# A change to a kernel

A Trainium2 kernel in raw Bass. Each change is traced through the code before it is run; then its result is given, and at the end why.

## The inputs

From the reference program:

~~~python
D_MODEL = 2048
BATCH = 1
SEQ = 256
DEPTH = 1
HEAD_DIM = 128
D_MIX = D_MODEL
N_MIX_HEADS = D_MIX // HEAD_DIM
RET_HEADS = N_MIX_HEADS // 4
GDN_HEADS = (N_MIX_HEADS - RET_HEADS) // 2
MOBA_HEADS = N_MIX_HEADS - RET_HEADS - GDN_HEADS
RET_W = RET_HEADS * HEAD_DIM
GDN_W = GDN_HEADS * HEAD_DIM
MOBA_W = MOBA_HEADS * HEAD_DIM
IN_WIDTH = 4 * RET_W + 4 * GDN_W + 2 * GDN_HEADS + 4 * MOBA_W
RET_CHUNK = 128
GDN_CHUNK = 64
GDN_CONV = 4
MOBA_BLOCK = 256
MOBA_TOP_K = 3
MOBA_Q_BLOCK = 64
RMS_EPS = 1e-6
kernel_name = 'hymba_style_retention_gdn_moba_block'
_drawn_inputs = setup_inputs
def setup_inputs(seed: int = 0) -> dict:
    key = jax.random.key(seed)
    ks = jax.random.split(key, 12)
    f32 = jnp.float32
    x = jax.random.normal(ks[0], (BATCH, SEQ, D_MODEL), f32)
    norm_w = 1.0 + 0.02 * jax.random.normal(ks[1], (DEPTH, D_MODEL), f32)
    w_in = jax.random.normal(ks[2], (DEPTH, D_MODEL, IN_WIDTH), f32) * D_MODEL ** -0.5
    conv_w = jax.random.normal(ks[3], (DEPTH, GDN_CONV, 3 * GDN_W), f32) * GDN_CONV ** -0.5
    a_log = jnp.log(jax.random.uniform(ks[4], (DEPTH, GDN_HEADS), f32, minval=1.0, maxval=16.0))
    dt = jnp.exp(jax.random.uniform(ks[5], (DEPTH, GDN_HEADS), f32,
                                    minval=math.log(1e-3), maxval=math.log(0.1)))
    dt_bias = dt + jnp.log(-jnp.expm1(-dt))
    ret_norm_w = 1.0 + 0.02 * jax.random.normal(ks[6], (DEPTH, RET_HEADS, HEAD_DIM), f32)
    gdn_norm_w = 1.0 + 0.02 * jax.random.normal(ks[7], (DEPTH, HEAD_DIM), f32)
    q_norm_w = 1.0 + 0.02 * jax.random.normal(ks[8], (DEPTH, HEAD_DIM), f32)
    k_norm_w = 1.0 + 0.02 * jax.random.normal(ks[9], (DEPTH, HEAD_DIM), f32)
    w_out = jax.random.normal(ks[10], (DEPTH, D_MIX, D_MODEL), f32) * D_MIX ** -0.5
    return {'x': x, 'norm_w': norm_w, 'w_in': w_in, 'conv_w': conv_w, 'a_log': a_log,
            'dt_bias': dt_bias, 'ret_norm_w': ret_norm_w, 'gdn_norm_w': gdn_norm_w,
            'q_norm_w': q_norm_w, 'k_norm_w': k_norm_w, 'w_out': w_out}
def setup_inputs(seed=0):
    import zlib
    import numpy as np
    out = dict(_drawn_inputs(seed))
    spreads = {}
    factors = {'norm_w': 3.392, 'ret_norm_w': 8.0, 'gdn_norm_w': 8.0, 'q_norm_w': 8.0, 'k_norm_w': 8.0}
    for name, (base, spread) in spreads.items():
        noise = np.random.default_rng([zlib.crc32(name.encode()), seed]).standard_normal(out[name].shape)
        drawn = base * np.exp(spread * noise) if base else spread * noise
        out[name] = jnp.asarray(drawn.astype(out[name].dtype))
    for name, factor in factors.items():
        out[name] = (out[name] * factor).astype(out[name].dtype)
    return out
~~~

## The kernel

This version passes the check below. Parts that the changes do not touch are left out, as marked.

~~~python
from contextlib import ExitStack
import numpy as np
import concourse.bass as bass
from concourse import mybir
F32 = mybir.dt.float32
F32R = mybir.dt.float32r
ALU = mybir.AluOpType
ACT = mybir.ActivationFunctionType
AX = mybir.AxisListType
P = 128
D = 2048
T = 256
C = T // P
KC = D // P
RET, GDN, MOBA = 4, 6, 6
RET_COL = 0
GDN_COL = 4 * RET * P
AB_COL = GDN_COL + 4 * GDN * P
MOBA_COL = AB_COL + 2 * GDN
AB = 2 * GDN
EPS = 1e-6
SCALE = float(P) ** -0.5
CONV = 4
PAD = CONV - 1
TK = 2
TPH = KC // TK
UPT = 4 * TK
HEADS = RET + GDN + MOBA
# ... lines 29 to 35 stand in the diff
LEVELS = 7
HALF = P // 2
HALVES = [(0, 0), (2, HALF), (1, 0), (3, HALF), (0, HALF), (2, 0), (1, HALF), (3, 0)]
K_ID, K_UP, K_ONE = 0, P, 2 * P
K_POW = 3 * P
K_FIRST = K_POW + 8
K_LEVEL = K_FIRST
K_DECAY = K_LEVEL + (LEVELS - 2) * HALF
K_DIST = K_DECAY + RET * P
K_FIRST_T = K_DIST + 3 * P
K_STACK = K_FIRST_T + HALF
K_KDEC = K_STACK + HALF
K_QDEC = K_KDEC + RET
K_COLS = K_QDEC + RET
R_NORM = 0
R_CONV = R_NORM + KC
R_RET = R_CONV + CONV * 3 * GDN
R_GDN = R_RET + RET
R_Q = R_GDN + 1
R_K = R_Q + 1
R_ROWS = R_K + 1
START = -10
U_GDN = {"gram": START, "ktr": 16, "vtok": 40, "t5": 64, "x6": 68, "y6": 72, "v0": 76, "s1": 81, "ks": 85, "v1": 90, "o": 95,
         "tr": 113}
for _l in range(1, LEVELS - 1):
    U_GDN[f"x{_l}"] = 12 * _l - 4
# ... lines 62 to 68 stand in the diff
    t = np.zeros((P, K_COLS), np.float64)
    p, c = np.arange(P)[:, None], np.arange(P)[None, :]
    t[:, K_ID:K_ID + P] = p == c
    t[:, K_UP:K_UP + P] = p <= c
    t[:, K_ONE:K_ONE + P] = 1
    c2 = np.arange(HALF)[None, :]
    for l in range(1, LEVELS - 1):
        b = 2 ** l
        t[:, K_LEVEL + (l - 1) * HALF:K_LEVEL + l * HALF] = ((p // b) % 2 == 1) & (c2 // b == p % HALF // b - 1)
    for h in range(RET):
        lg = np.log1p(-2.0 ** (-5.0 - h))
        t[:, K_DECAY + h * P:K_DECAY + (h + 1) * P] = np.where(c >= p, np.exp(np.maximum(c - p, 0) * lg), 0) * SCALE
# ... lines 81 to 89 left out
def layer(nc, x, norm_w, w_in, conv_w, a_log, dt_bias, ret_norm_w, gdn_norm_w, q_norm_w, k_norm_w, w_out,
          table, out):
    ctx = ExitStack()
    with ctx:
# ... lines 94 to 96 left out
        def S(name):
            if name not in sems:
                sems[name] = ctx.enter_context(nc.semaphore(name))
            return sems[name]
# ... lines 101 to 135 left out
        ab = sb("ab", [P, 16, C, GDN])
        wab_hi = sb("wab_hi", [P, KC, AB], F32R)
        wab_lo = sb("wab_lo", [P, KC, AB], F32R)
        bias = sb("bias", [P, 2, GDN])
# ... lines 140 to 186 left out
        def wait_used(eng, n):
# ... lines 188 to 190 left out
            elif g < HEADS and (g == 0 or q % 2):
                eng.wait_ge(S("proj_done"), 4 * g + q // 2 + 1)
            elif g < HEADS:
                eng.wait_ge(S("tile_used"), TPH - 1 + (g - 1) * TPH // 2 + q // 2 + 1)
            elif q < TPH - 1:
# ... lines 196 to 214 left out
        def _(sp):
# ... lines 216 to 218 left out
            def load(n):
# ... lines 220 to 223 left out
                elif n >= NRAW // 2:
                    sp.wait_ge(S("hT_psum"), 8)
                dst = w_raw[:, n % NRAW, :].rearrange("p (k n) -> p k n", k=TK)
                if group < HEADS:
                    kind, j = PAIRS[group // 2]
                    heads = {"gdn": GDN, "ret": RET, "moba": MOBA}[kind]
                    col = {"gdn": GDN_COL, "ret": RET_COL, "moba": MOBA_COL}[kind]
# ... lines 231 to 255 left out
            for n in range(TILES):
# ... lines 257 to 268 left out
                if n == NRAW - 1:
                    sp.dma_start(bias[:, 0, :], a_log[0:1, :].broadcast_to([P, GDN])).then_inc(S("bias_in"), 16)
                    sp.dma_start(bias[:, 1, :], dt_bias[0:1, :].broadcast_to([P, GDN])).then_inc(S("bias_in"), 16)
# ... lines 272 to 275 left out
        def _(act):
# ... lines 277 to 288 left out
            def first_tap(g, s):
                p, h = g // 2, g % 2
                j = PAIRS[p][1]
                act.wait_ge(S("evac"), 4 * g + s + 1)
                if j and s < 2:
                    act.wait_ge(S("silu_kq"), 4 * (j - 1) + 2 * h + 2)
                elif j:
                    act.wait_ge(S("silu_v"), j)
                act.activation(conv_at(h, {0: 1, 1: 0, 2: 2}[s]), raw[:, h, s, 0:T], ACT.Copy,
                               scale=pcol[:, R_CONV + s * GDN + 2 * j + h:][:, 0:1]).then_inc(S("tap"), 1)
            def send(n):
                g, c = n // 2, n % 2
                act.wait_ge(S("out_ready"), n + 1)
                act.dma_start(out[0, c * P:(c + 1) * P, g * 512:(g + 1) * 512],
                              sq[:, n % 2].rearrange("p c k t -> p (c k t)")).then_inc(S(f"out_sent{n % 2}"), 16)
            pos = [0]
            def advance(u):
                for v in range(pos[0], min(u, 64 * GROUPS)):
                    if finished(v):
# ... lines 308 to 314 stand in the diff
                    if v > 64 * HEADS and v % 64 == 0:
                        send(2 * (v // 64 - HEADS) - 2)
                        send(2 * (v // 64 - HEADS) - 1)
                pos[0] = max(pos[0], u)
            act.wait_ge(S("x0_in"), 16)
            act.activation(junk_a,
                           x_sb[:, 0, 0:1024], ACT.Square, accum_out=sm[:, 0:1]).then_inc(S("ss_act"), 1)
            act.wait_ge(S("x1_in"), 16)
            act.wait_ge(S("ss_act"), 1)
            act.activation(junk_a, x_sb[:, 1, 0:1024], ACT.Square, accum_out=sm[:, 2:3]).then_inc(S("ss_act"), 1)
            high_part(0)
            for k in range(KC):
# ... lines 327 to 337 left out
            act.activation(sm[:, 16:16 + GDN], bias[:, 0, :], ACT.Exp).then_inc(S("expa_done"), 1)
# ... lines 339 to 346 left out
            act.activation(ab[:, A_TB], mx[1][:, 0:2 * AB].rearrange("p (c h) -> p c h", c=C)[:, :, GDN:], ACT.Tanh,
# ... lines 348 to 364 left out
            def decay_exp(j):
                act.wait_ge(S("clip_done"), 4 * (j + 1))
                act.activation(ee[:, :, :], dd[:, :, :], ACT.Exp).then_inc(S("exp_decay"), 1)
            th3, cv3 = (b[:, :].rearrange("p (h s t) -> p h s t", h=2, s=3) for b in (th, cv))
            def tanh_kq(j, h):
                act.wait_ge(S("conv_kq"), 2 * j + h + 1)
                act.activation(th3[:, h, 0:2], cv3[:, h, 0:2], ACT.Tanh, scale=0.5).then_inc(S("tanh_kq"), 1)
            def square_first(j):
                act.wait_ge(S("silu_kq"), 4 * j + 2)
                act.activation(sq[:, 0], kq[:, 0], ACT.Square).then_inc(S("sq"), 1)
            def square_second(j):
                for i in range(2):
                    act.wait_ge(S("silu_kq"), 4 * j + 3 + i)
# ... lines 378 to 384 stand in the diff
                act.wait_ge(S("ktr"), j + 1)
                act.activation(ktok[:, :, :], mx[3][:, 0:2 * P].rearrange("p (h c) -> p h c", h=2), ACT.Copy).then_inc(S("ktok"), 1)
                act.wait_ge(S("conv_v"), 2 * j + 2)
                act.activation(th3[:, :, 2], cv3[:, :, 2], ACT.Tanh, scale=0.5).then_inc(S("tanh_v"), 1)
                advance(U["vtok"] + 2)
                act.wait_ge(S("vtok"), j + 1)
                act.wait_ge(S("g_scalars"), j + 1)
# ... lines 392 to 400 stand in the diff
                act.wait_ge(S("gs"), 6 * (j + 1))
                act.wait_ge(S("gtr"), j + 1)
# ... lines 403 to 410 stand in the diff
                    act.activation(v0[:, h, :], mx[3][:, h * P:(h + 1) * P], ACT.Copy,
                                   scale=sm[:, 124 + 2 * h:125 + 2 * h]).then_inc(S("v0"), 1)
                advance(U["s1"] + 1)
                act.wait_ge(S("s1_psum"), j + 1)
                act.activation(st[:, :, :], mx[1][:, 0:2 * P].rearrange("p (h c) -> p h c", h=2), ACT.Copy).then_inc(S("st"), 1)
                advance(U["v1"])
                act.wait_ge(S("v1_psum"), j + 1)
                for h in range(2):
                    act.activation(v1[:, h, :], mx[1][:, (2 + h) * P:(3 + h) * P], ACT.Copy,
                                   scale=sm[:, 125 + 2 * h:126 + 2 * h]).then_inc(S("v1"), 1)
                advance(U["o"] + 1)
# ... lines 422 to 432 stand in the diff
                act.wait_ge(S("os_full"), p + 1)
                for n in range(4):
                    act.wait_ge(S("os_sq"), 4 * p + n) if 4 * p + n else None
                    act.activation(sq_o[:, :], os_[:, n // 2, n % 2, :], ACT.Square,
                                   accum_out=sm[:, 48 + n:49 + n]).then_inc(S("os_sq"), 1)
            def mix_ret(p, j, base):
                U = {k: base + v for k, v in U_RET.items()}
                advance(U["gram"] + 2)
                act.wait_ge(S("r_vtok"), j + 1)
                act.activation(vr[:, :, :], four(mx[1][:, :]), ACT.Copy).then_inc(S("r_vr"), 1)
                for h in range(2):
                    act.activation(ktok[:, h, :], mx[2][:, h * P:(h + 1) * P], ACT.Copy,
                                   scale=cst[:, K_KDEC + 2 * j + h:K_KDEC + 2 * j + h + 1]).then_inc(S("r_ktok"), 1)
                advance(U["s1"])
                act.wait_ge(S("r_s1_psum"), j + 1)
                act.activation(st[:, :, :], mx[3][:, 0:2 * P].rearrange("p (h c) -> p h c", h=2), ACT.Copy).then_inc(S("r_st"), 1)
                advance(U["o"] - 2)
                gate_tanh(p)
                advance(U["o"] + 2)
                act.wait_ge(S("o_psum"), p + 1)
                act.activation(os_[:, :, :, :], mx[2][:, :].rearrange("p (h c e) -> p h c e", h=2, c=C), ACT.Copy).then_inc(S("os"), 1)
# ... lines 454 to 459 stand in the diff
                pr = th[:, 6 * P:12 * P].rearrange("p (h c) -> p h c", h=2)
                advance(U["nrm"])
                for h in range(2):
                    act.wait_ge(S("m_tr"), 2 * j + h + 1)
                    act.activation(sq[:, h].rearrange("p c k t -> p (c k t)"), mx[(3, 2)[h]][:, :], ACT.Square).then_inc(S("m_sq"), 1)
                act.wait_ge(S("m_vtok"), j + 1)
                act.activation(vr[:, :, :], four(mx[1][:, :]), ACT.Copy).then_inc(S("m_vr"), 1)
                advance(U["bc"])
                gate_tanh(p)
                advance(U["score"])
                act.wait_ge(S("score"), j + 1)
                for h in range(2):
# ... lines 472 to 485 left out
                split_y(p, Y_BLOCK["moba"] + 2 * j)
            tanh_kq(0, 0)
            advance(U_FIRST + 4)
            decay_exp(0)
            square_first(0)
            tanh_kq(0, 1)
            square_second(0)
            for p, (kind, j) in enumerate(PAIRS):
                {"gdn": mix_gdn, "ret": mix_ret, "moba": mix_moba}[kind](p, j, 128 * (p + 1) + (LATE if p == 0 else 0))
# ... lines 495 to 500 left out
        def _(pool):
# ... lines 502 to 514 left out
            def raw_free(g, s):
# ... lines 516 to 518 left out
                kind, j = PAIRS[p - 1]
                if s == 3:
                    pool.wait_ge(S("zg"), p)
                elif kind == "gdn":
                    pool.wait_ge(S("conv_v" if s == 2 else "conv_kq"), 2 * j + h + 1)
                elif kind == "ret":
# ... lines 525 to 533 left out
            def advance(u):
                for v in range(pos[0], min(u, 64 * HEADS + 1)):
                    if finished(v):
                        add_halves(*finished(v))
                pos[0] = max(pos[0], u)
# ... lines 539 to 541 left out
            def mix_gdn(p, j, base):
# ... lines 543 to 546 left out
                pool.wait_ge(S("g_norm"), j + 1)
# ... lines 548 to 551 left out
                split_y(p, Y_BLOCK["gdn"] + 2 * j)
            def mix_ret(p, j, base):
# ... lines 554 to 556 left out
                split_y(p, Y_BLOCK["ret"] + 2 * j)
            def mix_moba(p, j, base):
# ... lines 559 to 562 left out
                split_y(p, Y_BLOCK["moba"] + 2 * j)
            for p, (kind, j) in enumerate(PAIRS):
                {"gdn": mix_gdn, "ret": mix_ret, "moba": mix_moba}[kind](p, j, 128 * (p + 1) + (LATE if p == 0 else 0))
        @block.vector
        def _(dve):
# ... lines 568 to 576 left out
            def advance(u):
                for v in range(pos[0], min(u, 64 * GROUPS)):
                    n = v // UPT + LEAD
                    if v % UPT == LOW_AT and n < TILES:
                        low_part(dve, n, "lo_vec")
                    if v > 64 * HEADS and v % 64 == 0:
                        residual(2 * (v // 64 - HEADS) - 2)
                        residual(2 * (v // 64 - HEADS) - 1)
                pos[0] = max(pos[0], u)
# ... lines 586 to 627 left out
            def conv(j, h, s):
                dst = conv_at(h, {0: 1, 1: 0, 2: 2}[s])
                dve.wait_ge(S("tap"), 6 * j + 3 * h + s + 1)
                for k in range(1, CONV):
                    tap = pcol[:, R_CONV + k * 3 * GDN + s * GDN + 2 * j + h:][:, 0:1]
                    if k > 1:
                        conv_step[0] += 1
                        ins.then_inc(S("conv_step"), 1)
                        dve.wait_ge(S("conv_step"), conv_step[0])
                    ins = dve.scalar_tensor_tensor(dst, raw[:, h, s, k:k + T], tap, dst, ALU.mult, ALU.add)
                ins.then_inc(S(("conv_q", "conv_kq", "conv_v")[s]), 1)
# ... lines 639 to 643 left out
            for sec in range(3):
                conv(0, 0, sec)
# ... lines 646 to 650 left out
            def over_chunks(ap):
                return ap.unsqueeze(1).broadcast_to([P, C, GDN])
            dve.wait_ge(S("bias_in"), 2 * 16)
            dve.wait_ge(S("tanh_b"), 1)
            link(dve.tensor_tensor(ab[:, A_Z], mx[1][:, 0:2 * AB].rearrange("p (c h) -> p c h", c=C)[:, :, 0:GDN],
# ... lines 656 to 669 left out
            link(dve.tensor_tensor(ab[:, A_T2], ab[:, A_T2], over_chunks(sm[:, 16:16 + GDN]), ALU.mult))
# ... lines 671 to 675 left out
            link(dve.tensor_copy(ab[:, A_GC], mx[1][:, 0:C * GDN].rearrange("p (c h) -> p c h", c=C)))
            link(dve.tensor_scalar(ab[:, A_NGC], ab[:, A_GC], -1.0, None, ALU.mult))
            dve.tensor_tensor(ab[:, A_T2, 0, :], mx[1][:, C * GDN:(C + 1) * GDN], ab[:, A_GC, 0, :], ALU.subtract).then_inc(S("gc_done"), 1)
            dve.wait_ge(S("egc_done"), 2)
            link(dve.tensor_scalar(ab[:, A_NEGC], ab[:, A_EGC], -1.0, None, ALU.mult))
            link(dve.tensor_tensor(sm[:, 22:23], pcol[:, R_Q:R_Q + 1], pcol[:, R_K:R_K + 1], ALU.mult))
            dve.tensor_scalar(sm[:, 23:24], sm[:, 22:23], SCALE, None, ALU.mult).then_inc(S("wqk"), 1)
            dve.tensor_scalar(sm[:, 96:96 + RET + 1], pcol[:, R_RET:R_GDN + 1], 0.5, None, ALU.mult).then_inc(S("halfw"), 1)
            def gate(p):
                dve.wait_ge(S("tanh_z"), p + 1)
                dve.scalar_tensor_tensor(zg[:, p % 2, :, :], zg[:, p % 2, :, :], 1.0, raw[:, :, 3, PAD:], ALU.add, ALU.mult).then_inc(S("zg"), 1)
            def mean_square(p, gdn):
# ... lines 688 to 694 stand in the diff
            def norm_out(p, gdn):
                dve.wait_ge(S("o_pow"), p + 1)
                if gdn:
                    dve.tensor_tensor(sm[:, 60:64], sm[:, 56:60], sm[:, 108:112], ALU.mult).then_inc(S("o_fac"), 1)
                else:
                    dve.tensor_copy(sm[:, 60:64], sm[:, 56:60]).then_inc(S("o_fac"), 1)
                dve.wait_ge(S("o_fac"), p + 1)
                dve.tensor_tensor(on[:, :, :, :].rearrange("p h c e -> p (h c) e"), os_[:, :, :, :].rearrange("p h c e -> p (h c) e"),
                                  sm[:, 60:64].unsqueeze(2).broadcast_to([P, 4, P]), ALU.mult).then_inc(S("on"), 1)
            def silu_kq(j, h):
                dve.wait_ge(S("tanh_kq"), 2 * j + h + 1)
                for i in range(2):
                    dve.scalar_tensor_tensor(kq[:, h, :, i, :], th3[:, h, i].rearrange("p (c t) -> p c t", c=C), 1.0,
                                             cv3[:, h, i].rearrange("p (c t) -> p c t", c=C), ALU.add, ALU.mult).then_inc(S("silu_kq"), 1)
            def decay_clip(j):
                dve.wait_ge(S("gcb"), j + 1)
                for n in range(4):
                    h, c = n // 2, n % 2
                    dve.tensor_scalar(dd[:, n, :], mx[3][:, n * P:(n + 1) * P], ab[:, A_NGC, c, 2 * j + h:2 * j + h + 1], 0.0,
                                      ALU.add, ALU.min).then_inc(S("clip_done"), 1)
            def decay_mask(j):
                dve.wait_ge(S("exp_decay"), j + 1)
# ... lines 717 to 723 stand in the diff
                dve.tensor_scalar(nk, mx[3][:, 0:4], 4 * EPS, None, ALU.add).then_inc(S("g_nk"), 1)
                dve.wait_ge(S("g_nk"), j + 1)
                link(dve.reciprocal(sm[:, 120:124], nk))
                link(dve.tensor_tensor(coef, sm[:, 120:124].rearrange("p (h c) -> p h c", h=2),
                                       ab[:, A_BETA, :, 2 * j:2 * j + 2].rearrange("p c h -> p h c"), ALU.mult))
                dve.wait_ge(S("er1"), j + 1)
                dve.wait_ge(S("gram"), j + 1)
                for n in range(4):
                    at = (n % 2) * T
                    dve.scalar_tensor_tensor(mT[:, n, :], mx[n // 2][:, at:at + P], sm[:, 124 + n:125 + n], er[:, n, :],
                                             ALU.mult, ALU.mult).then_inc(S("mt"), 1)
                dve.wait_ge(S("mt"), 4 * j + 4)
                for a in (0, HALF):
                    first = cst[a:a + HALF, K_FIRST_T:K_FIRST_T + HALF].unsqueeze(1).broadcast_to([HALF, 4, HALF])
                    dve.tensor_tensor(gs[a:a + HALF, :, :], mT[a:a + HALF, :, a:a + HALF], first, ALU.mult).then_inc(S("gs_pairs"), 1)
# ... lines 739 to 752 left out
                def query_norm():
                    dve.wait_ge(S("g_pow"), 2 * j + 2)
                    link(dve.tensor_scalar(sm[:, 108:112], rq, SCALE, None, ALU.mult))
                    dve.scalar_tensor_tensor(sm[:, 112:116], sm[:, 108:112], 1.0 / P, sm[:, 108:112], ALU.mult, ALU.mult).then_inc(S("g_q2"), 1)
                advance(base - 3)
                for l in range(1, LEVELS):
                    dve.wait_ge(S("x_psum"), (LEVELS - 1) * j + l)
                    if l < LEVELS - 1:
                        mask = cst[:, K_LEVEL + (l - 1) * HALF:K_LEVEL + l * HALF].unsqueeze(1).unsqueeze(1)
                        dve.tensor_tensor(two_banks(xs[:, :, :]), solve_psum(0), mask.broadcast_to([P, 2, 2, HALF]),
                                          ALU.mult).then_inc(S("xs"), 1)
                    else:
# ... lines 765 to 774 stand in the diff
                    if l < LEVELS - 1:
                        dve.tensor_tensor(two_banks(gs[:, :, :]), two_banks(gs[:, :, :]), solve_psum(1), ALU.subtract).then_inc(S("gs"), 1)
                        if l < 5:
                            turn(l)
                        if l == 1:
                            advance(base + 5)
                        elif l == 2:
                            dve.wait_ge(S("tanh_v"), j + 1)
                            dve.scalar_tensor_tensor(vT[:, :, :], th3[:, :, 2], 1.0, cv3[:, :, 2], ALU.add, ALU.mult).then_inc(S("silu_v"), 1)
                            scalars()
                            gate(p)
                            advance(base + 21)
                        elif l == 3:
                            dve.wait_ge(S("ktok"), j + 1)
                            dve.tensor_scalar(sm[:, 28:32], mx[3][:, 2 * P:2 * P + 4], 4 * EPS, None, ALU.add).then_inc(S("g_norm"), 1)
                            advance(base + 29)
# ... lines 791 to 805 stand in the diff
                for h in range(2):
                    dve.tensor_scalar(v0s[:, h, :], mx[3][:, h * P:(h + 1) * P], sm[:, 116 + h:117 + h], None, ALU.mult).then_inc(S("v0s"), 1)
                advance(base + 77)
                dve.wait_ge(S("ks_psum"), j + 1)
                dve.wait_ge(S("vr"), 4 * j + 4)
# ... lines 811 to 834 stand in the diff
                dve.wait_ge(S("otr"), p + 1)
                dve.wait_ge(S("zg"), p + 1)
                for h in range(2):
                    ins = dve.scalar_tensor_tensor(yf[:, h, :], psum[:, h * T:(h + 1) * T], weights[h], zg[:, p % 2, h, :], ALU.mult, ALU.mult)
                    if h == 1:
                        ins.then_inc(S("yf_done"), 1)
            def mix_ret(p, j, base):
                U = {k: base + v for k, v in U_RET.items()}
                advance(base - 11)
                dve.wait_ge(S("r_gram"), j + 1)
                for h in range(2):
                    dec = cst[:, K_DECAY + (2 * j + h) * P:K_DECAY + (2 * j + h + 1) * P].unsqueeze(1).broadcast_to([P, C, P])
                    dve.tensor_tensor(aT[:, 2 * h:2 * h + 2, :], mx[0][:, h * T:(h + 1) * T].rearrange("p (c t) -> p c t", c=C), dec,
                                      ALU.mult).then_inc(S("r_at"), 1)
                advance(U["o"])
                dve.wait_ge(S("os"), p + 1)
                for h in range(2):
                    ins = dve.scalar_tensor_tensor(os_[:, h, 1, :], mx[3][:, (2 + h) * P:(3 + h) * P],
                                                   cst[:, K_QDEC + 2 * j + h:K_QDEC + 2 * j + h + 1],
                                                   os_[:, h, 1, :], ALU.mult, ALU.add)
                ins.then_inc(S("os_full"), 1)
                mean_square(p, False)
                gate(p)
# ... lines 858 to 863 stand in the diff
                pr = th[:, 6 * P:12 * P].rearrange("p (h c) -> p h c", h=2)
                advance(U["nrm"])
                for h in range(2):
                    dve.wait_ge(S("m_sq"), 2 * j + h + 1)
                    dve.tensor_reduce(sm[:, 118 + 4 * h:122 + 4 * h], sq[:, h].rearrange("p c k t -> p (c k) t"), AX.X, ALU.add).then_inc(S("m_nrm"), 1)
                dve.wait_ge(S("m_nrm"), 2 * j + 2)
                dve.tensor_scalar(sm[:, 80:88], sm[:, 118:126], 1.0 / P, EPS, ALU.mult, ALU.add).then_inc(S("m_norm"), 1)
                advance(U["bc"])
                dve.wait_ge(S("m_bc"), j + 1)
                for h in range(2):
                    dve.scalar_tensor_tensor(vT[:, h, :], raw[:, h, 1, PAD:], sm[:, 23:24], mx[2][:, h * T:(h + 1) * T], ALU.mult, ALU.mult).then_inc(S("knT"), 1)
                gate(p)
# ... lines 876 to 902 left out
            conv(0, 1, 0)
            advance(U_FIRST)
            decay_clip(0)
            silu_kq(0, 0)
            conv(0, 1, 1)
            decay_mask(0)
            advance(U_FIRST + 6)
            silu_kq(0, 1)
            for p, (kind, j) in enumerate(PAIRS):
                {"gdn": mix_gdn, "ret": mix_ret, "moba": mix_moba}[kind](p, j, 128 * (p + 1) + (LATE if p == 0 else 0))
# ... lines 913 to 916 left out
        def _(pe):
            pos = [0]
            def unit(v):
# ... lines 920 to 923 left out
                if g < HEADS:
                    s, kc = place(t, r)
                    first, last = kc == 0, kc == KC - 1
                    if first and g < 2:
                        pe.wait_ge(S("h_tmp"), s + 1)
                    if first and g:
# ... lines 930 to 937 left out
                    else:
                        pe.matmul(pj[s][:, :], high, hT[:, kc].rearrange("p a t -> p (a t)"), start=first, stop=False)
                        ins = pe.matmul(pj[s][:, 0:T], low, hT[:, kc, 0, :], start=False, stop=False)
                else:
# ... lines 942 to 945 left out
                    first, last = kc == 0, kc == KC - 1
                    bank = pj[(2 * (g - HEADS) + c) % 4]
                    if first and half == 0:
                        if g < HEADS + 2:
                            pe.wait_ge(S("ev_done"), 4 * (HEADS - 1) + 2 * (g - HEADS) + c + 1)
                        else:
                            pe.wait_ge(S("out_ready"), 2 * (g - HEADS - 2) + c + 1)
                    if kc % 2 == 0 and half == 0 and c == 0 and g == HEADS:
                        block_ready(kc // 2)
                    tok = slice(c * P, (c + 1) * P)
                    if half == 0:
                        ins = pe.matmul(bank[:, :], yT[:, kc, 0, tok], hi[:, k, :], start=first, stop=False)
                    else:
                        pe.matmul(bank[:, :], yT[:, kc, 1, tok], hi[:, k, :], start=False, stop=False)
                        ins = pe.matmul(bank[:, :], yT[:, kc, 0, tok], lo[:, k, :], start=False, stop=last)
                        if last:
                            ins.then_inc(S("out_psum"), 1)
# ... lines 963 to 971 stand in the diff
                    unit(v)
                pos[0] = max(pos[0], u)
            def x_blocks(b, c):
                for k in range(2 * b, 2 * b + 2):
                    ins = pe.transpose((pj + mx)[b][:, k % 2 * T + c * P:k % 2 * T + (c + 1) * P],
                                       x_sb[:, c, k * P:(k + 1) * P], ident)
                return ins
            pe.wait_ge(S("cst_in"), 16)
            pe.wait_ge(S("x0_in"), 16)
            for b in range(7):
                x_blocks(b, 0)
# ... lines 983 to 995 left out
            stream(64)
# ... lines 997 to 1004 left out
            stream(68)
# ... lines 1006 to 1011 left out
            stream(88)
            pe.wait_ge(S("g_done"), 1)
            for c in range(C):
                pe.matmul(mx[1][:, c * GDN:(c + 1) * GDN], upper, ab[:, A_G, c, :], start=True, stop=True)
            pe.matmul(mx[1][:, C * GDN:(C + 1) * GDN], ones, ab[:, A_G, 0, :], start=True, stop=True).then_inc(S("cum_psum"), 1)
            def decay_rows(j):
                for n in range(4):
                    h, c = n // 2, n % 2
                    ins = pe.transpose(mx[3][:, n * P:(n + 1) * P], ab[:, A_GC, c, 2 * j + h:2 * j + h + 1].broadcast_to([P, P]), ident)
                ins.then_inc(S("gcb"), 1)
            def mix_gdn(p, j, base):
                U = {k: base + v for k, v in U_GDN.items()}
                stream(U["gram"])
                def sums(first, i):
                    for h in range(2):
                        for c in range(C):
                            at = first + 2 * h + c
# ... lines 1029 to 1036 stand in the diff
                    for c in range(C):
                        ins = pe.matmul(mx[h][:, c * T:(c + 1) * T], kq[:, h, c, 0, :], kq[:, h, c].rearrange("p k t -> p (k t)"),
                                        start=True, stop=True)
                ins.then_inc(S("gram"), 1)
                for l in range(1, LEVELS):
                    stream(U[f"x{l}"])
                    if l < LEVELS - 1:
                        pe.wait_ge(S("gm"), 5 * j + l)
                    else:
                        pe.wait_ge(S("gm_last"), j + 1)
                    if l == 1:
                        pe.wait_ge(S("at"), 2 * j + 2)
# ... lines 1049 to 1055 left out
                    stream(U[f"y{l}"])
# ... lines 1057 to 1065 left out
                    if l == 1:
                        stream(U["ktr"])
                        pe.wait_ge(S("sq"), 3 * j + 3)
                        pe.wait_ge(S("g_nk"), j + 1)
                        for h in range(2):
                            pe.transpose(mx[3][:, h * P:(h + 1) * P], kq[:, h, 0, 0, :], ident)
                        sums(2 * P, 1).then_inc(S("ktr"), 1)
                    if l == 3:
                        stream(U["vtok"])
                        pe.wait_ge(S("silu_v"), j + 1)
                        if p:
                            pe.wait_ge(S("yf_done"), p)
# ... lines 1078 to 1086 stand in the diff
                        pe.wait_ge(S("gs"), 6 * (j + 1))
                        for n in range(4):
                            ins = pe.matmul(mx[2][0:HALF, n * HALF:(n + 1) * HALF], gs[0:HALF, n, :], ident[0:HALF, 0:HALF], start=True, stop=True)
                        ins.then_inc(S("gtr"), 1)
                stream(U["v0"])
# ... lines 1092 to 1098 stand in the diff
                stream(U["s1"])
                pe.wait_ge(S("v0s"), 2 * j + 2)
                for h in range(2):
                    ins = pe.matmul(mx[1][:, h * P:(h + 1) * P], ktok[:, h, :], v0s[:, h, :], start=True, stop=True)
                ins.then_inc(S("s1_psum"), 1)
                stream(U["ks"])
                pe.wait_ge(S("st"), j + 1)
                for h in range(2):
                    pe.matmul(mx[0][:, h * P:(h + 1) * P], kq[:, h, 1, 0, :], st[:, h, :], start=True, stop=True)
                    ins = pe.matmul(mx[0][:, (2 + h) * P:(3 + h) * P], kq[:, h, 1, 1, :], st[:, h, :], start=True, stop=True)
                ins.then_inc(S("ks_psum"), 1)
                stream(U["v1"])
# ... lines 1111 to 1114 left out
                stream(U["o"])
# ... lines 1116 to 1121 left out
                stream(U["tr"])
# ... lines 1123 to 1128 left out
            def mix_ret(p, j, base):
                U = {k: base + v for k, v in U_RET.items()}
                stream(U["gram"])
# ... lines 1132 to 1144 left out
                stream(U["s1"])
                pe.wait_ge(S("r_vr"), j + 1)
                pe.wait_ge(S("r_ktok"), 2 * j + 2)
                for h in range(2):
                    ins = pe.matmul(mx[3][:, h * P:(h + 1) * P], ktok[:, h, :], vr[:, 2 * h, :], start=True, stop=True)
                ins.then_inc(S("r_s1_psum"), 1)
                stream(U["qs"])
                pe.wait_ge(S("r_st"), j + 1)
                for h in range(2):
                    pe.matmul(mx[3][:, (2 + h) * P:(3 + h) * P], chunk_in(h, 0, 1), st[:, h, :], start=True, stop=True)
                pe.wait_ge(S("r_at"), 2 * j + 2)
                for n in range(4):
                    ins = pe.matmul(mx[2][:, n * P:(n + 1) * P], aT[:, n, :], vr[:, n, :], start=True, stop=True)
# ... lines 1158 to 1163 stand in the diff
                pt = [kq[:, h].rearrange("p c k t -> p (c k t)") for h in range(2)]
                stream(U["nrm"])
                pe.wait_ge(S("evac"), 8 * p + 7)
                pe.wait_ge(S("yf_done"), p)
                for h in range(2):
                    for n in range(4):
                        ins = pe.transpose(mx[(3, 2)[h]][:, n * P:(n + 1) * P], chunk_in(h, n // 2, n % 2), ident)
                    ins.then_inc(S("m_tr"), 1)
                for n in range(4):
                    ins = pe.transpose(mx[1][:, n * P:(n + 1) * P], chunk_in(n // 2, 2, n % 2), ident)
                ins.then_inc(S("m_vtok"), 1)
                stream(U["bc"])
# ... lines 1176 to 1180 left out
                stream(U["score"])
# ... lines 1182 to 1187 left out
                stream(U["pt"])
# ... lines 1189 to 1193 left out
                stream(U["o"])
# ... lines 1195 to 1201 left out
            stream(U_FIRST)
            pe.wait_ge(S("gc_done"), 1)
            decay_rows(0)
            for p, (kind, j) in enumerate(PAIRS):
                {"gdn": mix_gdn, "ret": mix_ret, "moba": mix_moba}[kind](p, j, 128 * (p + 1) + (LATE if p == 0 else 0))
            stream(64 * GROUPS)
_INS = ['x', 'norm_w', 'w_in', 'conv_w', 'a_log', 'dt_bias', 'ret_norm_w', 'gdn_norm_w', 'q_norm_w', 'k_norm_w',
        'w_out']
def kernel(**inputs):
# ... lines 1211 to 1216 left out
    for name in _INS:
        a = _np.ascontiguousarray(inputs[name])
        arrays[f"in_{name}_dram"] = a
        args.append(nc.dram_tensor(f"in_{name}_dram", a.shape, _mybir.dt.from_np(a.dtype), kind="ExternalInput").ap())
    arrays["table_dram"] = constants()
    args.append(nc.dram_tensor("table_dram", (P, K_COLS), F32, kind="ExternalInput").ap())
    args.append(nc.dram_tensor("out_0_dram", (1, T, D), F32, kind="ExternalOutput").ap())
# ... lines 1224 to 1226 left out
~~~

## The check

Each version is built for the chip and then run in the instruction-level simulator with its race detector on. The run must end, and the outputs must be finite and agree with the reference within bounds. A version can fail by a data race, a semaphore race, a deadlock, NaN or inf, wrong values, a read of memory that it has not written, or a refusal by the build. The simulator fills memory that was never written with NaN and refuses most reads of bytes that still belong to an earlier tile. The race detector takes semaphore waits and drains, with what follows from them, as order. Queue order serves between TensorE's matmuls and transposes, except in the row-tile case below; on another engine it does not order a compute instruction's write after an earlier compute instruction's read, whatever the distance. It also counts as data races, when nothing orders them, two engines on one PSUM bank and 32-partition quadrant, reads included; two matmuls from different row tiles of one tiling mode into one bank and quadrant; and two Pool instructions in which different Q7 cores both read or both write the same 16 partitions, the cores being counted from each operand's start partition. A wait on an engine's compute instruction covers its earlier compute instructions. Most reads of SBUF or PSUM bytes last written under another tensor's name are refused, padding included.

## Change 1, to the kernel above

~~~diff
--- before.py
+++ after.py
@@ -29,7 +29,7 @@
 GROUPS = HEADS + D // 512
 NRAW, NSPLIT, LEAD = 8, 4, 3
 TILES = GROUPS * TPH
-PAIRS = [("gdn", 0), ("gdn", 1), ("gdn", 2), ("ret", 0), ("ret", 1), ("moba", 0), ("moba", 1), ("moba", 2)]
+PAIRS = [("gdn", 0), ("ret", 0), ("gdn", 1), ("ret", 1), ("gdn", 2), ("moba", 0), ("moba", 1), ("moba", 2)]
 Y_BLOCK = {"ret": 0, "gdn": RET, "moba": RET + GDN}
 POOL_LO = (0, 2)
 LOW_AT = 4
@@ -62,7 +62,7 @@
     U_GDN[f"y{_l}"] = 12 * _l
 U_FIRST = 100
 LATE = 8
-U_RET = {"gram": -6, "s1": 2, "qs": 10, "o": 10, "tr": 30}
+U_RET = {"gram": -6, "s1": 2, "qs": 10, "o": 10, "tr": 30, "decay": 50}
 U_MOBA = {"nrm": -6, "bc": 8, "score": 14, "pt": 32, "o": 40}
 TAP_AFTER = 6
 def constants():
@@ -308,7 +308,7 @@
                         evacuate(*finished(v))
                     if v > 64 and finished(v - TAP_AFTER):
                         g, s = finished(v - TAP_AFTER)
-                        if 0 < g < GDN and s < 3:
+                        if g and PAIRS[g // 2][0] == "gdn" and s < 3:
                             first_tap(g, s)
                     if v % UPT == 0 and v // UPT + LEAD < TILES:
                         high_part(v // UPT + LEAD)
@@ -378,7 +378,6 @@
                     act.activation(sq[:, 1, :, i, :], kq[:, 1, :, i, :], ACT.Square).then_inc(S("sq"), 1)
             def mix_gdn(p, j, base):
                 U = {k: base + v for k, v in U_GDN.items()}
-                more = j + 1 < GDN // 2
                 advance(U["ktr"] - 4)
                 gate_tanh(p)
                 advance(U["ktr"] + 2)
@@ -392,9 +391,6 @@
                 for n in range(4):
                     act.activation(vr[:, n, :], mx[2][:, n * P:(n + 1) * P], ACT.Copy,
                                    scale=sm[:, 40 + n:41 + n]).then_inc(S("vr"), 1)
-                if more:
-                    advance(U["y4"])
-                    tanh_kq(j + 1, 0)
                 if j == 0:
                     act.wait_ge(S("wide_zero"), 1)
                 advance(U["t5"])
@@ -403,8 +399,6 @@
                 act.activation(gm[0:HALF, :, :], mx[2][0:HALF, 0:4 * HALF].rearrange("p (n c) -> p n c", n=4), ACT.Copy).then_inc(S("gm_last"), 1)
                 for a in (0, HALF):
                     act.activation(gt[a:a + HALF, :, a:a + HALF], gs[a:a + HALF, :, :], ACT.Copy).then_inc(S("gt_wide"), 1)
-                if more:
-                    decay_exp(j + 1)
                 advance(U["v0"] + 1)
                 act.wait_ge(S("v0s"), 2 * j + 2)
                 for h in range(2):
@@ -422,11 +416,6 @@
                 act.wait_ge(S("o_psum"), p + 1)
                 act.activation(os_[:, :, :, :], mx[2][:, :].rearrange("p (h c e) -> p h c e", h=2, c=C), ACT.Copy).then_inc(S("os"), 1)
                 squares(p)
-                if more:
-                    square_first(j + 1)
-                    advance(base + 109)
-                    tanh_kq(j + 1, 1)
-                    square_second(j + 1)
                 advance(U["tr"] + 4)
                 split_y(p, Y_BLOCK["gdn"] + 2 * j)
             def squares(p):
@@ -454,6 +443,14 @@
                 squares(p)
                 advance(U["tr"])
                 split_y(p, Y_BLOCK["ret"] + 2 * j)
+                advance(base + 48)
+                tanh_kq(j + 1, 0)
+                advance(U["decay"] + 5)
+                decay_exp(j + 1)
+                square_first(j + 1)
+                advance(base + 109)
+                tanh_kq(j + 1, 1)
+                square_second(j + 1)
             def mix_moba(p, j, base):
                 U = {k: base + v for k, v in U_MOBA.items()}
                 lg = th[:, 0:6 * P].rearrange("p (h c) -> p h c", h=2)
@@ -688,7 +685,7 @@
                 dve.wait_ge(S("os_sq"), 4 * p + 4)
                 if gdn:
                     dve.tensor_tensor(sm[:, 104:108], sm[:, 48:52], sm[:, 112:116], ALU.mult).then_inc(S("o_ms0"), 1)
-                    dve.wait_ge(S("o_ms0"), p + 1)
+                    dve.wait_ge(S("o_ms0"), PAIRS[p][1] + 1)
                     dve.tensor_scalar(sm[:, 52:56], sm[:, 104:108], EPS, None, ALU.add).then_inc(S("o_ms"), 1)
                 else:
                     dve.tensor_scalar(sm[:, 52:56], sm[:, 48:52], 1.0 / P, EPS, ALU.mult, ALU.add).then_inc(S("o_ms"), 1)
@@ -717,7 +714,6 @@
                 dve.tensor_tensor(er[:, :, :], ee[:, :, :], upper.unsqueeze(1).broadcast_to([P, 4, P]), ALU.mult).then_inc(S("er1"), 1)
             def mix_gdn(p, j, base):
                 U = {k: base + v for k, v in U_GDN.items()}
-                more = j + 1 < GDN // 2
                 advance(base - 11)
                 nk, rk, rq, coef = sm[:, 24:28], sm[:, 32:36], sm[:, 36:40], sm[:, 124:128].rearrange("p (h c) -> p h c", h=2)
                 dve.wait_ge(S("k_norm"), j + 1)
@@ -765,10 +761,6 @@
                         dve.tensor_copy(two_banks(xs[HALF:P, :, :]), solve_psum(0)[HALF:P]).then_inc(S("xs"), 1)
                     if l == 1:
                         conv(j, 1, 2)
-                    elif l == 3 and more:
-                        conv(j + 1, 0, 0)
-                    elif l == 4 and more:
-                        conv(j + 1, 0, 1)
                     else:
                         advance(base + {2: 13, 3: 29, 4: 37, 5: 53, 6: 61}[l])
                     dve.wait_ge(S("y_psum"), (LEVELS - 1) * j + l)
@@ -791,15 +783,10 @@
                         elif l == 4:
                             advance(base + 45)
                         elif l == 5:
-                            if more:
-                                decay_clip(j + 1)
-                                conv(j + 1, 0, 2)
                             advance(base + 53)
                     else:
                         dve.tensor_scalar(two_banks(gt[0:HALF, :, HALF:P]), solve_psum(1)[0:HALF], -1.0, None, ALU.mult).then_inc(S("gt_done"), 1)
                         query_norm()
-                        if more:
-                            decay_mask(j + 1)
                         advance(base + 69)
                 dve.wait_ge(S("v0_psum"), j + 1)
                 dve.wait_ge(S("g_el"), j + 1)
@@ -811,24 +798,16 @@
                 for h in range(2):
                     dve.scalar_tensor_tensor(vr[:, 2 * h + 1, :], mx[0][:, h * P:(h + 1) * P], ab[:, A_NEGC, 1, 2 * j + h:2 * j + h + 1],
                                              vr[:, 2 * h + 1, :], ALU.mult, ALU.add).then_inc(S("vr1"), 1)
-                if more:
-                    conv(j + 1, 1, 0)
                 advance(base + 85)
                 dve.wait_ge(S("os"), p + 1)
                 for h in range(2):
                     ins = dve.scalar_tensor_tensor(os_[:, h, 1, :], mx[0][:, (2 + h) * P:(3 + h) * P], ab[:, A_EGC, 1, 2 * j + h:2 * j + h + 1],
                                                    os_[:, h, 1, :], ALU.mult, ALU.add)
                 ins.then_inc(S("os_full"), 1)
-                if more:
-                    silu_kq(j + 1, 0)
                 advance(base + 93)
                 mean_square(p, True)
-                if more:
-                    conv(j + 1, 1, 1)
                 advance(base + 101)
                 norm_out(p, True)
-                if more:
-                    silu_kq(j + 1, 1)
                 advance(base + 109)
                 gated_pair(p, mx[2], [sm[:, 96 + RET:97 + RET]] * 2)
             def gated_pair(p, psum, weights):
@@ -858,6 +837,21 @@
                 norm_out(p, False)
                 advance(U["tr"])
                 gated_pair(p, mx[0], [sm[:, 96 + 2 * j + h:97 + 2 * j + h] for h in range(2)])
+                conv(j + 1, 0, 0)
+                advance(base + 41)
+                conv(j + 1, 0, 1)
+                advance(base + 53)
+                decay_clip(j + 1)
+                silu_kq(j + 1, 0)
+                advance(base + 61)
+                conv(j + 1, 0, 2)
+                decay_mask(j + 1)
+                advance(base + 93)
+                conv(j + 1, 1, 0)
+                advance(base + 101)
+                conv(j + 1, 1, 1)
+                advance(base + 109)
+                silu_kq(j + 1, 1)
             def mix_moba(p, j, base):
                 U = {k: base + v for k, v in U_MOBA.items()}
                 lg = th[:, 0:6 * P].rearrange("p (h c) -> p h c", h=2)
@@ -963,9 +957,8 @@
                 if r == UPT - 1 and not last:
                     ins.then_inc(S("tile_used"), 1)
             def block_ready(b):
-                order = {"ret": 3, "gdn": 0, "moba": 5}
-                kind = "ret" if b < 2 else "gdn" if b < 5 else "moba"
-                p = order[kind] + b - {"ret": 0, "gdn": 2, "moba": 5}[kind]
+                kind, first = ("ret", 0) if b < 2 else ("gdn", 2) if b < 5 else ("moba", 5)
+                p = PAIRS.index((kind, b - first))
                 pe.wait_ge(S("y_lo"), p + 1)
             def stream(u):
                 for v in range(pos[0], min(u, 64 * GROUPS)):
@@ -1029,8 +1022,7 @@
                             ins = pe.matmul(mx[3][:, at:at + 1], sq[:, h, c, i, :], ones[:, 0:1], start=True, stop=True)
                     return ins
                 pe.wait_ge(S("sq"), 3 * j + 2)
-                if j == 0:
-                    pe.wait_ge(S("clip_done"), 4)
+                pe.wait_ge(S("clip_done"), 4 * j + 4)
                 sums(0, 0).then_inc(S("k_norm"), 1)
                 pe.wait_ge(S("silu_kq"), 4 * j + 4)
                 for h in range(2):
@@ -1078,9 +1070,6 @@
                         for n in range(4):
                             ins = pe.transpose(mx[2][:, n * P:(n + 1) * P], vT[:, n // 2, (n % 2) * P:(n % 2 + 1) * P], ident)
                         ins.then_inc(S("vtok"), 1)
-                    if l == 4 and j + 1 < GDN // 2:
-                        pe.wait_ge(S("g_norm"), j + 1)
-                        decay_rows(j + 1)
                     if l == LEVELS - 2:
                         stream(U[f"t{l}"])
                         pe.wait_ge(S("vr"), 4 * j + 4)
@@ -1092,7 +1081,6 @@
                 pe.wait_ge(S("gt_wide"), 2 * j + 2)
                 pe.wait_ge(S("gt_done"), j + 1)
                 pe.wait_ge(S("g_norm"), j + 1)
-                pe.wait_ge(S("clip_done"), 4 * min(j + 2, GDN // 2))
                 for h in range(2):
                     ins = pe.matmul(mx[3][:, h * P:(h + 1) * P], gt[:, 2 * h, :], vr[:, 2 * h, :], start=True, stop=True)
                 ins.then_inc(S("v0_psum"), 1)
@@ -1158,6 +1146,9 @@
                 ins.then_inc(S("o_psum"), 1)
                 stream(U["tr"])
                 out_transposes(p, mx[0])
+                stream(U["decay"])
+                pe.wait_ge(S("os_full"), p + 1)
+                decay_rows(j + 1)
             def mix_moba(p, j, base):
                 U = {k: base + v for k, v in U_MOBA.items()}
                 pr = th[:, 6 * P:12 * P].rearrange("p (h c) -> p h c", h=2)
~~~

### Trace

1. Hunks in order.
- `PAIRS` becomes gdn0, ret0, gdn1, ret1, gdn2, moba0..2.
- `U_RET` gains `decay: 50`.
- The ACT tap guard becomes `g and PAIRS[g // 2][0] == "gdn"`.
- ACT `mix_gdn` loses the look-ahead `tanh_kq`, `decay_exp` and squares. ACT `mix_ret` gains them for j+1 (th, cv, ee, sq).
- The `o_ms0` wait uses the gdn index.
- DVE `mix_gdn` loses conv/clip/mask/silu of j+1. DVE `mix_ret` gains them (cv, dd, er, kq, mx[3]).
- `block_ready` uses `PAIRS.index`.
- PE: the `clip_done` wait becomes `4 * j + 4` for every j. `decay_rows(j + 1)` and the wait before v0 leave `mix_gdn`. `decay_rows(j + 1)` enters `mix_ret` behind `os_full`.

2. Is each gdn pair prepared exactly once? Pair 0 is prepared before the loop. ret0 (p=1) prepares j+1=1 for p=2, and ret1 (p=3) prepares 2 for p=4. gdn2 prepares nothing and moba follows. Closed.

3. Does the tap order still match `6*j + 3*h + s + 1`? The guard admits g=1, 4, 5, 8, 9. Group 4 gives j=1, h=0 and needs taps 7, 8, 9; group 5 needs 10 to 12; groups 8 and 9 need 13 to 18. Group 0 supplies 1 to 3 in code left out, as before, and group 1 supplies 4 to 6. Could `PAIRS[g // 2]` be indexed with 8? `evacuate(*finished(v))` runs for all v up to `64 * GROUPS`. `finished` is left out, but the pool caps its own use at `64 * HEADS + 1`, so output groups have no section to evacuate. No printed line gives g=16.

4. Taps overwrite cv. `first_tap(4, 0)` waits `silu_kq >= 4*0+0+2`, the old h=0 reader; `first_tap(5, 0)` waits 4. Section 2 waits `silu_v >= 1`. For j=2 these become 6, 8 and 2. The ACT readers of cv, the tanh calls, precede the silu. The printed parts of `mix_ret` that the change does not add touch neither th nor cv. Closed.

5. Can the three engines block in ret0, base 256?
- DVE runs `gated_pair` at 286, then `conv(1,0,0)`. It needs tap 7 from ACT, which after `split_y` advances to 304. `split_y` depends on `yf_done`, issued just before the conv.
- DVE has then done units below 286, so low tiles up to 284//8+3 = 38, whose units end at 311. PE can stream to 306.
- DVE at 297 runs `conv(1,0,1)`, needing tap 8. ACT reaches 304 before `tanh_kq(1,0)`, the bound the old code used with y4 = base+48.
- ACT waits `conv_kq >= 3`; that conv supplies it. DVE advances to 309 and `low_part` at 308 is tile 41. Its `high_part` is at ACT unit 304, which is after the tanh, and the tanh does not need DVE any more. No cycle.
- `decay_clip(1)` waits `gcb >= 2`; PE reaches 306, and `os_full >= 2` was issued before `mean_square`. Closed.
- ACT advances to 311, and `decay_exp(1)` waits `clip_done >= 8`, supplied. `square_first(1)` waits `silu_kq >= 6`, supplied before DVE goes to 317.
- DVE at 317 runs `conv(1,0,2)` (tap 9, which ACT issues on its way to 311) and `decay_mask(1)` (`exp_decay >= 2`). Both are reachable.
- At 349 and 357 come `conv(1,1,0)` and `conv(1,1,1)`, taps 10 and 11. ACT issues these before 365, the same bound as the old base+109. `tanh_kq(1,1)` waits `conv_kq >= 4`, supplied; `silu_kq(1,1)` waits `tanh_kq >= 4`. Closed.

6. Does PE at the next gdn find its counts? j=1: `sq >= 5` needs both squares after the first three: square_first makes 4, square_second 5 and 6. `clip_done >= 8` and `silu_kq >= 8` are reached. PE arrives at unit 374, above 365, so ACT and DVE are not starved of projections. ret1 repeats this at base 512 with j=2.

7. mx[3] in ret. `decay_rows` writes all 512 columns. Earlier readers are ACT `r_st` (columns 0:256) and DVE (`mx[3][:, (2 + h) * P...]`). `os_full` is on the second DVE read, and a wait covers the first. DVE had waited for `os`, which is behind `r_st` on ACT. Then `decay_clip` reads, and PE `sums(0, 0)` waits `clip_done >= 4*j+4`. Closed, including bank collisions.

8. mx[0]: ret's `out_transposes(p, mx[0])` is read by DVE in `gated_pair`, and the next gdn gram writes mx[0] with no printed `yf_done` wait before it. Is this a race? PE waits `silu_kq >= 4*j+4`. That last increment comes from `silu_kq(j + 1, 1)`, behind `gated_pair` on DVE, and a wait covers earlier instructions. Closed. mx[1] was read by ACT `r_vr`, which PE waited for. mx[2] was read by ACT `os`, and `os_full` follows it.

9. The removed `clip_done` wait before v0: no `decay_rows` now lands in mx[3] inside `mix_gdn`. Its remaining readers, ktok and the `g_norm` op, are covered by the retained `g_norm` wait, since DVE waits `ktok` first. Closed.

10. Reused SBUF. `silu_kq(j + 1, 0)` writes kq[:,0]; PE's reads for the previous gdn precede ret's `o_psum`, which DVE sees through `os`. er was last used in the previous gdn, and ee in the `decay_mask` before it, behind the same chain. `square_first` writes sq[:,0], whose PE readers precede the `o_psum` ACT waited for. dd is rewritten after DVE's `decay_mask` wait on the previous `exp_decay`. Printed ret code writes vr, ktok, st, aT, os_; the next gdn refills those its printed lines use. gt's zero quarter is not written by any printed ret line, so `wide_zero` at j=0 still holds.

11. raw reuse. For g=4 the pool looks at `PAIRS[1]`, ret0, and waits on its ret branch (left out). For g=2, 3 it waits `conv_kq`/`conv_v` at 2*0+h+1, and for g=6, 7 at 2*1+h+1. Section 3 waits `zg >= p`. `first_tap` and `conv` read raw behind `evac` and `tap`.

12. Pair-count against kind-count. `o_ms0` rises once per gdn: p=0, 2, 4 need 1, 2, 3, and `PAIRS[p][1] + 1` gives those. The old p+1 would have asked 3 at p=2. `o_ms`, `os_full`, `on`, `zg`, `yf_done` rise for both kinds in the printed code, so p+1 is right. `block_ready`: block 0 gives p=1, block 1 p=3, blocks 2 to 4 p=0, 2, 4, blocks 5 to 7 p=5 to 7.

13. New neighbours. gdn0 (base 136) to ret0 (base 256): PE transposes at 249, then the ret gram at 250; ACT goes to 253 and DVE to 245, so positions stay monotone. The ret gram waits are left out; ret0 followed a gdn pair before. gdn2 to moba0: PE waits `yf_done >= 5` before writing mx[3], mx[2] and mx[1]. ACT's sq write follows its `o_psum` wait, so the PE reads of sq are over.

14. Forecast: every printed count, order and bank closes. The riskiest access is the next gdn gram over mx[0] after ret's output transposes, closed by `pe.wait_ge(S("silu_kq"), 4 * j + 4)`. Next is `decay_rows` into mx[3], closed by the `os_full` wait. What remains is the chance of a pair-indexed wait in lines left out. A pass is expected.

Verdict before the run: it passes the check (chance of passing: 80 in 100).

### Result

The version passed the check. It also gave the right result on a Trainium2 chip.

## Why change 1 passed

A near version deadlocked:

~~~text
DeadlockException: Deadlock detected!
simulate(): machine quiescent with 47 timeline(s) still parked — deadlock:
  core 0 I-1046: parked on SemWait { wait: SyncWait { sync_type: semaphore, id: 175, ant_name: Some("yf_done"), wait_mode: sem_ge_imm, wait_value: Some(3), wait_reg: None }, receive_overhead_ns: 8 }
  core 0 I-1725: parked on SemWait { wait: SyncWait { sync_type: semaphore, id: 202, ant_name: Some("o_ms"), wait_mode: sem_ge_imm, wait_value: Some(3), wait_reg: None }, receive_overhead_ns: 35 }
[cut]
~~~

From that version to this one:

~~~diff
--- before.py
+++ after.py
@@ -686,5 +686,5 @@
                 if gdn:
                     dve.tensor_tensor(sm[:, 104:108], sm[:, 48:52], sm[:, 112:116], ALU.mult).then_inc(S("o_ms0"), 1)
-                    dve.wait_ge(S("o_ms0"), p + 1)
+                    dve.wait_ge(S("o_ms0"), PAIRS[p][1] + 1)
                     dve.tensor_scalar(sm[:, 52:56], sm[:, 104:108], EPS, None, ALU.add).then_inc(S("o_ms"), 1)
                 else:
~~~

`o_ms0` is incremented only in the `if gdn:` branch of `mean_square`, so it counts gdn pairs, while `p` counts all pairs. In the old order gdn held p = 0, 1, 2 and the two counts agreed. In the new `PAIRS` gdn sits at p = 0, 2, 4. At gdn1 (p = 2, j = 1) the counter stands at 2 after the instruction just issued. `dve.wait_ge(S("o_ms0"), PAIRS[p][1] + 1)` asks for 2 and is met; at gdn2 it asks for 3 and is met.

The near version asked `p + 1`, which is 3 at p = 2, and the only instruction that could raise the counter to 3 lies later on the same DVE queue. DVE stops there. `o_ms`, which rises once per pair of either kind, stays at 2, and the message shows a timeline parked on `o_ms` at 3. `yf_done` comes from the later `gated_pair`, and another timeline is parked on it at 3. The printed part of the message does not name the `o_ms0` wait; the one-line diff does.

The rule comes from the code and the message: a wait value must count the increments of that semaphore, not the position of the pair. `o_ms`, `os_full`, `on`, `zg` and `yf_done` rise for both kinds, so `p + 1` stays right for them.

The trace in hindsight. Step 12 decided it: it gives the values 1, 2, 3 and says that the old p+1 "would have asked 3 at p=2", which is exactly the near version's stop.

Step 6 holds: "PE arrives at unit 374, above 365". 374 is 384 - 10, the gram point. With base = 256, `advance(base + 109)` is 365. `pe.wait_ge(S("sq"), 3 * j + 2)` with j = 1 asks for 5, and this is met by `square_second`'s first increment.

The result settles the doubts about left-out pair-indexed waits in this order of pairs. Steps 3, 11 and 13 leaned on left-out lines: `finished`, the pool's ret branch, the ret gram waits.

To carry over. When the order of kinds in a list like `PAIRS` changes, check for each semaphore whether it is raised once per pair or once per pair of one kind, and that every wait on it uses the matching index.
